# A change to a kernel

A Trainium2 kernel in Tile. Each change is traced through the code before it is run; then its result is given, and at the end why.

## The inputs

From the reference program:

~~~python
D_MODEL = 1024
BATCH = 1
SEQ = 512
DEPTH = 1
DEC_BATCH = 8
DEC_SEQ = 8
PAST_LEN = 4096
PAGE_SIZE = 128
SSM_INNER = D_MODEL
SSM_HEAD_DIM = 64
SSM_HEADS = SSM_INNER // SSM_HEAD_DIM
SSM_GROUPS = 2
SSM_STATE = 128
SSM_CONV = 4
SSM_CHUNK = 64
SSM_CONV_DIM = SSM_INNER + 2 * SSM_GROUPS * SSM_STATE
ML_HEADS = 4
ML_V_DIM = D_MODEL // ML_HEADS
ML_QK_DIM = ML_V_DIM // 2
ML_INNER = ML_HEADS * ML_V_DIM
ML_QK_WIDTH = ML_HEADS * ML_QK_DIM
ML_CHUNK = 64
MIX_WIDTH = SSM_INNER + ML_INNER
IN_WIDTH = SSM_INNER + SSM_CONV_DIM + SSM_HEADS + 2 * ML_QK_WIDTH + ML_INNER + 2 * ML_HEADS + ML_INNER
N_MEM = 256
X_HEADS = 4
X_HEAD_DIM = D_MODEL // X_HEADS
X_WIDTH = X_HEADS * X_HEAD_DIM
FFN_HIDDEN = ((8 * D_MODEL + 3 * 256 - 1) // (3 * 256)) * 256
EPS = 1e-6
kernel_name = 'hymba_ssd_mlstm_memxattn_step'
~~~

The reference program's inputs, by name, type and shape:

~~~text
x_prompt: float32 [1, 512, 1024]
x_sample: float32 [8, 8, 1024]
mem_prompt: float32 [1, 256, 1024]
state_ssm: float32 [1, 8, 16, 64, 128]
state_conv: float32 [1, 8, 3, 1536]
state_mlstm_c: float32 [1, 8, 4, 128, 256]
state_mlstm_n: float32 [1, 8, 4, 128]
state_mlstm_m: float32 [1, 8, 4]
cache_mem_k: float32 [1, 8, 256, 4, 256]
cache_mem_v: float32 [1, 8, 256, 4, 256]
g_pre_mix: float32 [1, 1024]
w_in: float32 [1, 1024, 5656]
conv_w: float32 [1, 4, 1536]
conv_b: float32 [1, 1536]
dt_bias: float32 [1, 16]
a_log: float32 [1, 16]
d_skip: float32 [1, 16]
g_ssm_out: float32 [1, 1024]
b_igate: float32 [1, 4]
b_fgate: float32 [1, 4]
g_mlstm_out: float32 [1, 1024]
w_out: float32 [1, 2048, 1024]
g_post_mix: float32 [1, 1024]
g_mem: float32 [1, 1024]
w_mem_k: float32 [1, 1024, 1024]
w_mem_v: float32 [1, 1024, 1024]
g_pre_x: float32 [1, 1024]
w_xq: float32 [1, 1024, 1024]
w_xo: float32 [1, 1024, 1024]
g_post_x: float32 [1, 1024]
g_pre_ffn: float32 [1, 1024]
w_gate: float32 [1, 1024, 2816]
w_up: float32 [1, 1024, 2816]
w_down: float32 [1, 2816, 1024]
g_post_ffn: float32 [1, 1024]
~~~

## The kernel

This version passes the check below. Parts that the changes do not touch are left out, as marked.

~~~python
from contextlib import ExitStack
import ml_dtypes
import numpy as np
import concourse.bacc as bacc
import concourse.bass as bass
import concourse.tile as tile
from concourse import mybir
from concourse.bass_utils import run_bass_kernel_spmd
F32 = mybir.dt.float32
F32R = mybir.dt.float32r
BF16 = mybir.dt.bfloat16
AF = mybir.ActivationFunctionType
ALU = mybir.AluOpType
AX = mybir.AxisListType
PSUM = bass.MemoryType.PSUM
P = 128
T = 576
TP = 512
TS = 64
NB = 8
KT = 8
# ... lines 22 to 24 left out
HALVES = [(0, 256), (256, 320)]
HCHUNKS = [CHUNKS[:2], CHUNKS[2:]]
EHALVES = [(0, 288), (288, 288)]
ECHUNKS = [[(0, 128), (128, 128), (160, 128)], [(288, 128), (416, 128), (448, 128)]]
NFFN = 22
CB = 603
CS = 515
# ... lines 32 to 88 left out
CUT = 512
# ... lines 90 to 94 left out
def build(nc, tc, ctx, I, O):
    V, A, G, S, TE = nc.vector, nc.scalar, nc.gpsimd, nc.sync, nc.tensor
    mm = TE.matmul
    cp = ctx.enter_context(tc.tile_pool(name="const", bufs=1))
    wp = ctx.enter_context(tc.tile_pool(name="weights", bufs=1))
# ... lines 100 to 106 left out
    def SL(slot, name, dt=F32, shape=(P, KT, T)):
        return big.tile(list(shape), dt, name=name, tag="s%d" % slot, bufs=1)
    def GP(name="g"):
        return pg.tile([P, 512], F32, name=name, tag="g")
    def MP(name="m"):
# ... lines 112 to 131 left out
    loads = []
    def split_w(src, n=1024, cut=CUT, acc=False, pool=None, to=None, raw=None):
        if raw is None:
            raw = wp.tile([P, 1024], F32, name="raw", tag="raw", bufs=2)
        loads.append(S.dma_start(raw[:, :n], src))
        if to:
            split(*to, raw[:, :n])
            return to
        hi, lo = [(pool or wp).tile([P, 1024], F32R, name=k, tag=k, bufs=NWX if pool else 3) for k in ("whi", "wlo")]
        A.copy(hi[:, :n], raw[:, :n])
        for e, a, b in ((V, 0, cut), (G, cut, n)):
            if b > a and e is G and acc:
                A.activation(lo[:, a:b], hi[:, a:b].bitcast(F32), AF.Copy, scale=-1.0)
                G.dma_start(lo[:, a:b], src[:, a:b], accum_op=ALU.add)
            elif b > a:
                e.tensor_tensor(lo[:, a:b], raw[:, a:b], hi[:, a:b].bitcast(F32), op=ALU.subtract)
        return hi, lo
    def split(hi, lo, src, eng=None):
        A.copy(hi, src)
        (eng or V).tensor_tensor(lo, src, hi.bitcast(F32), op=ALU.subtract)
    def gemm(ps, units, xh, xl, t0, n, k0=0, k1=None, order=None):
# ... lines 153 to 160 left out
    def gemm2(units, xh, xl, evac, name, halves=(0, 1), alloc=None, order=None, parts=HALVES):
        for i in halves:
            t0, n = parts[i]
            ps = (alloc or GP)(name)[:, :n]
            m = gemm(ps, units, xh, xl, t0, n, order=order)
            evac(t0, n, ps)
        return m
    def act(t):
        return lambda k, t0, n: t[:, k, t0:t0 + n]
# ... lines 170 to 172 left out
        ps = (alloc or BP)("ps_ss")
# ... lines 174 to 186 left out
        V.tensor_tensor(a, y, y, op=ALU.mult)
        V.scalar_tensor_tensor(a, a, -0.5, v, op0=ALU.mult, op1=ALU.mult)
        rops.append(V.scalar_tensor_tensor(r, a, 1.5, y, op0=ALU.add, op1=ALU.mult))
        return r
    def rstd_rows(rc, chunks, out, alloc=None):
        for c0 in range(0, len(chunks), 3):
# ... lines 193 to 212 left out
    def load_mem(hl, raw):
        for k in range(KT):
            A.activation(hl[:, 0, k, :], raw[:, k, :], AF.Copy, scale=PAR("g_mem", k))
            V.scalar_tensor_tensor(hl[:, 1, k, :], raw[:, k, :], PAR("g_mem", k), hl[:, 0, k, :].bitcast(F32),
                                   op0=ALU.mult, op1=ALU.subtract)
    stv = ExitStack()
    ml = stv.enter_context(tc.tile_pool(name="ml", bufs=1, reuse_waits="tile"))
    CT = ml.tile([P, 5, 104], F32, name="CT")
    cumst = ml.tile([80, T], BF16, name="cumst")
    sxst = ml.tile([68, T], BF16, name="sxst")
    mrow = ml.tile([4, TS], F32, name="mrow")
    ncum = ml.tile([P, 4, 16], F32, name="ncum")
    wend = ml.tile([P, 5, 16], F32, name="wend")
    decp = ml.tile([P, 4, 16], F32, name="decp")
    wendm = ml.tile([P, 5, 4], F32, name="wendm")
    scalem = ml.tile([P, 4, 4], F32, name="scalem")
    expnm = ml.tile([P, 4, 4], F32, name="expnm")
    xraw = SL(2, "xraw")
    uh = SL(3, "uh", F32R, (P, KT, 640))
    ul = SL(4, "ul", F32R)
    xs = SL(5, "xs")
    U, UL = act(uh), act(ul)
    rxb = ml.tile([P, T], F32, name="rxb")
    wz = ml.tile([P, 256], BF16, name="wz")
    V.memset(wz, 0.0)
    psw = MP("ps_warm")
    for _ in range(NWARM):
        mm(psw[:, 0:256], wz[:, 0:128], wz, start=True, stop=True, skip_group_check=True)
    S.dma_start(par, I["par"])
    wi = [[wp.tile([P, 1024], F32R, name=k, tag=k, bufs=3) for k in ("whi", "wlo")] for _ in range(2)]
    raws = [wp.tile([P, 1024], F32, name="raw", tag="raw", bufs=2) for _ in range(2)]
    for k in range(KT):
        if k % 2 == 0:
            c = slice(128 * k, 128 * k + 256)
            S.dma_start(raws[0][:, c], I["win"][1][:, c])
        S.dma_start(xraw[:, k, :], I["xT"][:, k, :])
        if k % 2 == 0:
            S.dma_start(raws[1][:, c], I["win"][2][:, c])
            split(wi[0][0][:, c], wi[0][1][:, c], raws[0][:, c])
        uhk = A.activation(uh[:, k, 0:T], xraw[:, k, :], AF.Copy, scale=PAR("g_pre", k))
        ulk = V.scalar_tensor_tensor(ul[:, k, :], xraw[:, k, :], PAR("g_pre", k), uh[:, k, 0:T].bitcast(F32),
                                     op0=ALU.mult, op1=ALU.subtract)
        if k % 2 == 0:
            split(wi[1][0][:, c], wi[1][1][:, c], raws[1][:, c])
    S.dma_start(c32, I["c32"])
    S.dma_start(c16, I["c16"])
    ps0 = [[GP("ps_in")[:, :n] for _, n in HALVES], [GP("ps_in")[:, :256], MP("ps_in")[:, :320]]]
# ... lines 260 to 267 left out
    with tc.issue_after(uhk.ins), tc.issue_after(ulk.ins):
        w2 = split_w(I["win"][3], cut=1024)
    st = ExitStack()
    sp = st.enter_context(tc.tile_pool(name="startp", bufs=1, reuse_waits="tile"))
    ssqx = sp.tile([P, 640], F32, name="ssqx")
    G.memset(ssqx[:, T:640], 1.0)
    with tc.high_priority(offset=300), tc.issue_after(uhk.ins), tc.issue_after(ulk.ins):
        for k in range(KT):
            last = add_sq(sp, ssqx, xraw[:, k, :], k)
    ps0.append([MP("ps_in")[:, :n] for _, n in HALVES])
    gemm(ps0[2][0], [(*w2, KT)], U, UL, 0, 256)
    stop = gemm(ps0[2][1], [(*w2, KT)], U, UL, 256, 320, 0, NSS)
    with tc.issue_after(stop.ins), tc.high_priority(offset=300):
        rx = rstd_cols([ssqx], CHUNKS, "rx")
    with tc.issue_after(ssq_mm[-1].ins):
        gemm(ps0[2][1], [(*w2, KT)], U, UL, 256, 320, NSS, KT)
    with tc.issue_after(last[0].ins):
# ... lines 285 to 287 left out
    with tc.issue_after(last[0].ins), tc.issue_after(last[1].ins):
        w3 = split_w(I["win"][4], cut=1024)
    ps0.append([BP("ps_in")[:, :256], None])
    stop = gemm(ps0[3][0], [(*w3, KT)], U, UL, 0, 256)
    with tc.issue_after(stop.ins), tc.high_priority(offset=300):
        rstd_rows(rx, CHUNKS, rxb)
    st.close()
    def in_tile(i, evac, cut=CUT):
        if i < 5:
            for (t0, n), ps in zip(HALVES, ps0[i - 1]):
                if ps is None:
                    ps = GP("ps_in")[:, :n]
                    with tc.issue_after(rows[-1].ins):
                        gemm(ps, [(*w3, KT)], U, UL, t0, n)
                evac(t0, n, xs[:, 5 + i, t0:t0 + n] if i < 3 else ps)
        else:
            with tc.issue_after(pows[0].ins), tc.issue_after(rops[0].ins):
# ... lines 305 to 311 stand in the diff
    bc = bcp.tile([P, 4, T], F32, name="bc")
    cdup = bcp.tile([16, 2, TS], F32, name="cdup")
    stgp = ExitStack()
    gp_ = stgp.enter_context(tc.tile_pool(name="gates", bufs=1, reuse_waits="tile"))
    xg = gp_.tile([68, T], F32, name="xg", tag="xg")
    gb = cp.tile([P, 1], F32, name="gb")
    mcol = cp.tile([P, 1], F32, name="mcol")
# ... lines 319 to 321 left out
    def gate_tile():
        with tc.issue_after(rops[0].ins):
            hi, lo = split_w(I["win"][0], cut=1024)
        h3, l3 = [w.rearrange("p (k c) -> p k c", c=P) for w in (hi, lo)]
        V.tensor_copy(h3[:, :, 64:104], l3[:, :, 0:40])
        for t0, n in HALVES:
            ps = GP("ps_in")[:, :n]
            for k in range(KT):
                mm(ps[0:104, :], h3[:, k, 0:104], U(k, t0, n), start=k == 0, stop=k == KT - 1, skip_group_check=True)
                mm(ps[0:40, :], h3[:, k, 0:40], UL(k, t0, n), start=False, stop=k == KT - 1, skip_group_check=True)
# ... lines 332 to 335 left out
            A.activation(xc, xc, AF.Identity, bias=gb[0:40, :], scale=C32("sgn")[0:40, :])
    st = ExitStack()
    cv = st.enter_context(tc.tile_pool(name="conv", bufs=1, reuse_waits="tile"))
    convo = cv.tile([P, 12, 27], F32, name="convo")
    cst = cv.tile([P, 12, NB, 3], F32, name="cst")
    S.dma_start(cst, I["convst"])
    def conv_tile(j, dst):
        cb = cv.tile([P, 604], F32, name="cb", tag="cb", bufs=2)
        G.memset(cb[:, 0:3], 0.0)
        sm = cb[:, CS:CB].rearrange("p (b t) -> p b t", t=11)
        G.tensor_copy(sm[:, :, 0:3], cst[:, j, :, :])
        def ev(t0, n, ps):
            V.tensor_tensor(cb[:, 3 + t0:259 + t0], ps[:, 0:256], rxb[:, t0:t0 + 256], op=ALU.mult)
            if t0:
                V.tensor_tensor(sm[:, :, 3:11], ps[:, 256:320].rearrange("p (b t) -> p b t", t=8),
# ... lines 351 to 353 left out
        G.tensor_copy(convo[:, j, 3:27].rearrange("p (b t) -> p b t", t=3), sm[:, :, 8:11])
        e = V
        ac = cv.tile([P, 604], F32, name="ac", tag="ac", bufs=2)
        A.activation(ac[:, 0:600], cb[:, 0:600], AF.Identity, scale=PAR("convw", 4 * j), bias=PAR("convb", j))
# ... lines 358 to 363 left out
    qk = SL(1, "qk")
    def qk_tile(j):
        in_tile(13 + j, lambda t0, n, ps: V.scalar_tensor_tensor(
            qk[:, j, t0:t0 + n], ps, float(P ** -0.5) if j < 4 else 1.0, rxb[:, t0:t0 + n], op0=ALU.mult, op1=ALU.mult))
# ... lines 368 to 374 left out
    S.dma_start(O["convo"], convo)
    st.close()
# ... lines 377 to 379 left out
    S.dma_start(rmask, I["rmask"])
    ig = row("ig")
    S.dma_start(ig[32:36, :], xg[36:40, :])
# ... lines 383 to 385 left out
    A.activation(e1, e1, AF.Exp, scale=-1.0)
    pl = row("pl", 36)
    V.tensor_scalar(pl, e1, L1P[9], None, op0=ALU.mult)
    for k in range(8, -1, -1):
        V.scalar_tensor_tensor(pl, pl, L1P[k], e1, op0=ALU.add, op1=ALU.mult)
    V.scalar_tensor_tensor(pl, x36, 0.0, pl, op0=ALU.max, op1=ALU.add)
# ... lines 392 to 394 left out
    V.tensor_tensor_scan(cum, rmask, la, 0.0, op0=ALU.mult, op1=ALU.add)
    r4 = slice(32, 36)
    r1 = row("r1", 100)
    with tc.issue_after(pows[0].ins):
        G.memset(r1, 0.0)
# ... lines 400 to 402 left out
    l2, gpr = row("l2", tag="e1"), row("gpr", tag="rmask")
# ... lines 404 to 419 left out
    r2 = row("r2", 4, tag="i2")
# ... lines 421 to 432 left out
        V.tensor_tensor(d1, src, bt, op=ALU.subtract)
        V.tensor_copy(bt, d1)
        A.copy(st_[32:32 + n, :], bt)
        V.tensor_tensor(d1, d1, bt, op=ALU.subtract)
# ... lines 437 to 468 left out
    st = ExitStack()
    sd = st.enter_context(tc.tile_pool(name="ssd", bufs=1, reuse_waits="tile"))
    maskp4 = C16("maskp").unsqueeze(1).to_broadcast([P, 4, P])
    def ssd_prompt(g):
        Bt, Ct = bc[:, g, :], bc[:, 2 + g, :]
        ps = MP("ps_bt")
# ... lines 475 to 478 left out
        ps = MP("ps_cb")
        for c in range(4):
            mm(ps[:, c * P:(c + 1) * P], Bt[:, c * P:(c + 1) * P], Ct[:, c * P:(c + 1) * P], start=True, stop=True,
               skip_group_check=True)
# ... lines 483 to 553 left out
    sd = st2.enter_context(tc.tile_pool(name="ssds", bufs=1, side="right", reuse_waits="tile"))
# ... lines 555 to 559 left out
        ps = BP("ps_xts")
# ... lines 561 to 564 left out
    ps = BP("ps_bts")
# ... lines 566 to 579 left out
    for g in range(2):
# ... lines 581 to 588 left out
        G.tensor_tensor(lm, lm, masks8, op=ALU.add)
# ... lines 590 to 593 left out
        for h in range(8):
            k, j = h % 2, (8 * g + h) // 2
            mm(psi[64 * k:64 * k + 64, j * TS:(j + 1) * TS], xdts[:, 8 * g + h, :], lm[:, h, :], start=True, stop=True,
               skip_group_check=True)
# ... lines 598 to 600 left out
    ps = BP("ps_eg")
# ... lines 602 to 630 left out
    ps = BP("ps_yt")
# ... lines 632 to 639 left out
    zp = stv.enter_context(tc.tile_pool(name="zp", bufs=1, reuse_waits="tile"))
# ... lines 641 to 649 left out
        for c0 in range(0, len(chunks), 2):
# ... lines 651 to 681 left out
    st = ExitStack()
    mp_ = st.enter_context(tc.tile_pool(name="mlp", bufs=1, reuse_waits="tile"))
# ... lines 684 to 691 left out
        V.tensor_tensor(d, d, ex, op=ALU.max)
# ... lines 693 to 696 left out
        V.tensor_tensor(v, d, d, op=ALU.mult)
        V.tensor_tensor(v, v, ss, op=ALU.mult)
        V.tensor_scalar(v, v, 1.0 / 256.0, EPS, op0=ALU.mult, op1=ALU.add)
        G.tensor_tensor(yy, v, C32("nhalf")[:, :n4], op=ALU.pow)
        V.tensor_tensor(a, yy, yy, op=ALU.mult)
        V.scalar_tensor_tensor(a, a, -0.5, v, op0=ALU.mult, op1=ALU.mult)
        V.scalar_tensor_tensor(a, a, 1.5, yy, op0=ALU.add, op1=ALU.mult)
        V.tensor_tensor(a, a, d, op=ALU.mult)
        return a
    for h in range(4):
# ... lines 707 to 718 left out
        for c in range(4):
            mm(pss[:, c * P:(c + 1) * P], k[:, c * P:(c + 1) * P], q[:, c * P:(c + 1) * P], start=True, stop=True,
               skip_group_check=True)
        V.tensor_tensor(dm, dm, pss, op=ALU.mult)
# ... lines 723 to 748 left out
        for dv in range(2):
# ... lines 750 to 752 left out
            A.copy(qk[:, 4 * dv + h, 0:TP], pst)
    st2 = ExitStack()
    ms = st2.enter_context(tc.tile_pool(name="mls", bufs=1, side="right", reuse_waits="tile"))
    psb = BP("ps_ds")
    pb3 = psb[:, 0:256].rearrange("p (h t) -> p h t", h=4)
    for h in range(4):
        mm(psb[:, h * TS:(h + 1) * TS], sel[:68, h:h + 1].to_broadcast([68, P]), sxst[:, TP:T], start=h == 0, stop=h == 3,
           skip_group_check=True)
    es = ms.tile([P, 4, TS], F32, name="es")
    A.activation(es, pb3, AF.Exp)
    masks4 = C16("masks")[:TS, :].unsqueeze(1).to_broadcast([TS, 4, TS])
    ds_ = ms.tile([TS, 4, TS], F32, name="ds_")
    V.tensor_tensor(ds_, pb3[:TS], CT[:TS, 4, 64:68].unsqueeze(2).to_broadcast([TS, 4, TS]), op=ALU.add)
    G.tensor_tensor(ds_, ds_, masks4, op=ALU.add)
    A.activation(ds_, ds_, AF.Exp)
    pss = BP("ps_ss")
    for h in range(4):
        mm(pss[:TS, h * TS:(h + 1) * TS], qk[:, 4 + h, TP:T], qk[:, h, TP:T], start=True, stop=True, skip_group_check=True)
# ... lines 771 to 773 left out
    for b in range(NB):
        G.tensor_tensor(qpad[:, :, b, (b % 4) * 8:(b % 4) * 8 + 8], qk[:, 0:4, TP + 8 * b:TP + 8 * b + 8],
                        es[:, :, 8 * b:8 * b + 8], op=ALU.mult)
    psk = BP("ps_ks")
    for h in range(4):
        TE.transpose(psk[:TS, h * P:(h + 1) * P], qk[:, 4 + h, TP:T], ident)
    kws = ms.tile([TS, 4, P], F32, name="kws")
    V.tensor_tensor(kws, psk[:TS, :].rearrange("p (h k) -> p h k", h=4),
                    wendm[:TS, 4, :].unsqueeze(2).to_broadcast([TS, 4, P]), op=ALU.mult)
    for hb in range(2):
        r = slice(32 * hb, 32 * hb + 32)
        kst, vst = stacks(ms, kws.rearrange("p h k -> p (h k)"), vts.rearrange("p h k -> p (h k)"), hb)
        psn = BP("ps_nh")
        for h in range(4):
            mm(psn[32 * h:32 * h + 32, 0:257], ds_[r, h, r], vt[4][r, h, 0:257], start=True, stop=False,
               tile_position=(32 * hb, 32 * h), skip_group_check=True)
        for b in range(4):
            bb = 4 * hb + b
            c0 = ms.tile([P, 4, 258], F32, name="c0", tag="t4", bufs=3)
            S.dma_start(c0, I["c0"][bb])
            for h in range(4):
                mm(psn[32 * h:32 * h + 32, 0:257], qpad[:, h, bb, :], c0[:, h, 0:257], start=False, stop=b == 3,
                   skip_group_check=True)
            km = ms.tile([96, 512], F32R, name="km", tag="km", bufs=1)
            A.activation(km, kst.bitcast(F32), AF.Copy, scale=C32("bmask")[:96, b:b + 1])
            cn = c0
            for h in range(4):
                ps = BP("ps_cu")
                mm(ps[:, 0:258], km[:, h * P:(h + 1) * P], vst[:, h * 258:(h + 1) * 258], start=True, stop=True)
                V.scalar_tensor_tensor(cn[:, h, :], c0[:, h, :], es[:, h, 8 * bb + 7:8 * bb + 8], ps[:, 0:258],
                                       op0=ALU.mult, op1=ALU.add)
            S.dma_start(O["cs"][bb], cn)
# ... lines 806 to 808 left out
        V.tensor_tensor(m4, C32("m4")[:4, :].rearrange("p (h t) -> p h t", h=4),
                        mrow[:, r].unsqueeze(1).to_broadcast([4, 4, 32]), op=ALU.mult)
# ... lines 811 to 813 left out
        A.activation(ex, psx[:, 0:1], AF.Exp, scale=-1.0)
# ... lines 815 to 820 left out
        A.copy(qk[:, :, TP + 32 * hb:TP + 32 * hb + 32], pst[:, 0:256].rearrange("p (d t) -> p d t", d=8))
    st2.close()
    st.close()
    def tmp():
        return ml.tile([P, 512], F32, name="tmp", tag="tmp", bufs=2)
    def z_evac(j):
        def ev(t0, n, ps):
            t = tmp()[:, 0:n]
            V.tensor_tensor(ps, ps, rxb[:, t0:t0 + n], op=ALU.mult)
            A.activation(t, ps, AF.Tanh, scale=0.5)
# ... lines 831 to 833 left out
            add_sq(None, ssqg[j // 4], yj, j % 4, n, t0=t0, q=t)
        return ev
    ssqg = [zp.tile([P, 640], F32, name="ssqg%d" % g) for g in range(2)]
    for g in range(2):
        G.memset(ssqg[g][:, T:640], 1.0)
    for j in range(8):
        in_tile(21 + j, z_evac(j))
# ... lines 841 to 846 stand in the diff
    def gn_stats(g):
        gn_rc[g] = ssqg[g], rstd_cols([ssqg[g]], CHUNKS, "rg%d" % g, 512.0, GP)
    def gn_apply(g):
        rb, rc = gn_rc[g]
        rb = rb[:, 0:T]
# ... lines 852 to 858 stand in the diff
    def og_evac(j):
        def ev(t0, n, ps):
            t = tmp()[:, 0:n]
            V.tensor_tensor(t, ps, rxb[:, t0:t0 + n], op=ALU.mult)
            A.activation(t, t, AF.Tanh, scale=0.5)
            hm = qk[:, 4 * (j % 2) + j // 2, t0:t0 + 256]
            V.scalar_tensor_tensor(hm, t[:, 0:256], 1.0, hm, op0=ALU.add, op1=ALU.mult)
            if t0:
                G.tensor_copy(ogs[:, j, :], t[:, 256:320])
        return ev
    GN = {0: lambda: gn_stats(0), 1: lambda: gn_stats(1), 2: lambda: gn_apply(0), 4: lambda: gn_apply(1)}
    for j in range(8):
# ... lines 871 to 886 stand in the diff
    pn.append(ctx.enter_context(tc.tile_pool(name="pn", bufs=1, space=PSUM, reuse_waits="tile")))
    def ssq_tile(name):
        ssq = ph.tile([P, 640], F32, name=name, tag="ssq", bufs=2)
        G.memset(ssq[:, T:640], 1.0)
        return ssq
    def post_rstd(i, ssq, rb, name):
        return rstd_rows(rstd_cols([ssq], HCHUNKS[i], name, alloc=B0), HCHUNKS[i], rb, B0)
    def post_add(i, f, x, rb, js=range(8), pool=True):
        t0, n = HALVES[i]
        c = slice(t0, t0 + n)
# ... lines 897 to 900 left out
    def pre_parts(i, x, h_, l_, gain, js=range(8)):
        t0, n = HALVES[i]
        c = slice(t0, t0 + n)
        for j in js:
            A.activation(h_[:, j, c], x[:, j, c], AF.Copy, scale=PAR(gain, j))
            V.scalar_tensor_tensor(l_[:, j, c], x[:, j, c], PAR(gain, j), h_[:, j, c].bitcast(F32),
                                   op0=ALU.mult, op1=ALU.subtract)
    def pre_sums(i, x, ssq, js=range(8)):
        t0, n = HALVES[i]
# ... lines 910 to 919 left out
    def weights(key, src, n=1024, pool=None, cut=CUT, acc=False):
# ... lines 921 to 925 left out
        kept.append((key, split_w(src, n, cut, acc, pool)))
# ... lines 927 to 929 left out
    f = SL(5, "f_mix")
    st = ExitStack()
    at = st.enter_context(tc.tile_pool(name="attn", bufs=1, reuse_waits="tile"))
# ... lines 933 to 935 left out
    evs, ahead = [], []
    def presplit(n):
        while ahead:
            n_, c, t_ = ahead.pop(0)
            h_ = at.tile([P, 1024], F32R, name="preh", tag="prh", bufs=1)
            with tc.issue_after(evs[-1].ins):
                A.copy(h_[:, c], t_[:, c])
            V.tensor_tensor(t_[:, c], t_[:, c], h_[:, c].bitcast(F32), op=ALU.subtract)
            G.dma_start(pre[:, n_, c], t_[:, c])
        for _ in range(n):
            n_ = turns.pop(0)
            k, j = PRE[n_]
            c = slice(512 if j == 5 else 0, 1024)
            t_ = at.tile([P, 1024], F32, name="prel", tag=("pr", "prl", "mv")[n_ % 3], bufs=1)
            G.dma_start(t_[:, c], I[{"xo": "wxo", "g": "wgate", "u": "wup"}[k]][j][:, c])
# ... lines 951 to 967 stand in the diff
            V.scalar_tensor_tensor(memh[:, 1, k, :], memraw[:, k, :], PAR("g_mem", k), memh[:, 0, k, :].bitcast(F32),
                                   op0=ALU.mult, op1=ALU.subtract)
            add_sq(ph, ssqm, memraw[:, k, :], k, 256)
    rmem = {}
    def memory_norm():
        rmem[0] = rstd_cols([ssqm], CHUNKS[:2], "rmem", alloc=B1)
        rstd_rows(rmem[0], CHUNKS[:2], rmem_b, B1)
    def o2_evac(j):
        def ev(t0, n, ps):
            fj = f[:, j, t0:t0 + n]
            V.tensor_tensor(fj, fj, ps, op=ALU.add)
            add_sq(ph, ssq, fj, j, n, t0=t0)
            evs.append(A.activation(fj, fj, AF.Copy, scale=PAR("g_pmix", j)))
# ... lines 981 to 1008 stand in the diff
    with tc.issue_after(m.ins):
        rc = rstd_cols([ssq], HCHUNKS[1], "po1", alloc=B0)
# ... lines 1011 to 1027 stand in the diff
            V.tensor_tensor(mo[:, kk, :], ps, rmem_b, op=ALU.mult)
            split(mk[:, 0, kk, :], mk[:, 1, kk, :], mo[:, kk, :], None if ws else G)
        S.dma_start(O["mk"][:, 2 * h:2 * h + 2, :], mo)
# ... lines 1031 to 1037 stand in the diff
            split(mv[:, 0], mv[:, 1], mo)
            S.dma_start(O["mv"][:, :, h * 256:(h + 1) * 256], mo)
        m = gemm_tok(I["wmv"][h], mem_act(0), mem_act(1), CHUNKS[:2], ev, units=ws)
# ... lines 1041 to 1047 stand in the diff
        def ev(t0, n, ps):
            c = slice(t0, t0 + 256)
            A.copy(qh[:, j, c], ps[:, 0:256])
            V.tensor_tensor(ql[:, j, c], ps[:, 0:256], qh[:, j, c].bitcast(F32), op=ALU.subtract)
            if t0:
# ... lines 1053 to 1067 stand in the diff
                t = 2 * tp + t2
                o = pss[:, t2 * 256:(t2 + 1) * 256]
                for kk in range(2):
                    j = 2 * h + kk
                    a_, b_ = qh[:, j, t * P:(t + 1) * P], ql[:, j, t * P:(t + 1) * P]
                    mm(o, a_, mk[:, 0, kk, :], start=kk == 0, stop=False, skip_group_check=True)
                    mm(o, b_, mk[:, 0, kk, :], start=False, stop=False, skip_group_check=True)
                    mm(o, a_, mk[:, 1, kk, :], start=False, stop=kk == 1, skip_group_check=True)
            V.reduce_max(mx[:, 2 * tp:2 * tp + 2], pss.rearrange("p (a m) -> p a m", a=2), axis=AX.X)
            V.tensor_tensor(mx[:, 2 * tp:2 * tp + 2], mx[:, 2 * tp:2 * tp + 2], nscol[:, 2 * tp:2 * tp + 2], op=ALU.mult)
            for t2 in range(2):
                t = 2 * tp + t2
                A.activation(pr[:, t, :], pss[:, t2 * 256:(t2 + 1) * 256], AF.Exp, scale=scol[:, t:t + 1],
                             bias=mx[:, t:t + 1], accum_out=sm[:, t:t + 1])
            c2 = slice(2 * tp, 2 * tp + 2)
            V.reciprocal(sm[:, c2], sm[:, c2])
            (V if tp else G).tensor_tensor(pr[:, c2], pr[:, c2], sm[:, c2].unsqueeze(2).to_broadcast([P, 2, 256]),
                                           op=ALU.mult)
        return pr
    def attn_values(h, pr, mv):
        prh = at.tile([P, 2, 512], F32R, name="prh", tag="prh", bufs=1)
        prl = at.tile([P, 2, 512], F32R, name="prl", tag="prl", bufs=1)
        for m in range(2):
            pst = MP("ps_pt")
            for t in range(4):
                TE.transpose(pst[:, t * P:(t + 1) * P], pr[:, t, m * P:(m + 1) * P], ident)
            split(prh[:, m, :], prl[:, m, :], pst)
        for dv in range(2):
            j = 2 * h + dv
            pso = MP("ps_ov")
            cc = slice(dv * P, (dv + 1) * P)
# ... lines 1099 to 1102 left out
            split(oh[:, j, 0:TP], ol[:, j, 0:TP], pso)
    kv = [s5[:, 1024 * i:1024 * i + 1024] for i in range(3)]
    turn = [0]
    def cached(src):
        t_ = kv[turn[0] % len(kv)].rearrange("p (h m) -> p h m", h=4)
        turn[0] += 1
        S.dma_start(t_, src)
        return t_
    def pick(dst, hb, src, lhs, name):
        for pair in range(2):
            ps = (B0, B1)[pair](name)
            for b2 in range(2):
                b = 2 * pair + b2
                o = ps[:, 256 * b2:256 * b2 + 256]
                for d in range(2):
                    t_ = cached(src[4 * hb + b, :, d])
                    for h in range(4):
                        mm(o[32 * h:32 * h + 32, :], lhs(h, d), t_[:, h, :], start=d == 0, stop=d == 1,
                           skip_group_check=True)
            for b2 in range(2):
                b = 2 * pair + b2
                o = ps[:, 256 * b2:256 * b2 + 256]
                if b == 0:
                    V.tensor_scalar(dst, o, C32("bmask")[:, 0:1], None, op0=ALU.mult)
                else:
                    V.scalar_tensor_tensor(dst, o, C32("bmask")[:, b:b + 1], dst, op0=ALU.mult, op1=ALU.add)
# ... lines 1129 to 1136 stand in the diff
        V.reciprocal(sm, sm)
        V.tensor_scalar(pr, pr, sm, None, op0=ALU.mult)
        pst = (B0, B1)[hb]("ps_pts")
        for m in range(2):
            TE.transpose(pst[:, m * P:(m + 1) * P], pr[:, m * P:(m + 1) * P], ident)
        A.copy(pt, pst[:, 0:256])
    def attn_samples_v(hb):
        pt, ot = s5[:, 3584 + 256 * hb:3840 + 256 * hb], s5[:, 4096 + 256 * hb:4352 + 256 * hb]
        tt = slice(TP + 32 * hb, TP + 32 * hb + 32)
        pick(ot, hb, I["vc"], lambda h, m: pt[:, m * P + 32 * h:m * P + 32 * h + 32], "ps_os")
# ... lines 1147 to 1153 left out
        V.tensor_tensor(ol4, p4, oh4.bitcast(F32), op=ALU.subtract)
    mk, m = mem_key(3, wm[:2])
    with tc.issue_after(m.ins):
        rc = rstd_cols([ssq], HCHUNKS[0], "po0", alloc=B0)
    mv, m = mem_value(3, wm[2:])
    with tc.issue_after(m.ins):
# ... lines 1160 to 1169 left out
    with tc.issue_after(m.ins):
        rc2[1] = rstd_cols([ssq2], HCHUNKS[1], "p21", alloc=B1)
    m = xq(5, 1)
    with tc.issue_after(m.ins):
        rstd_rows(rc2[1], HCHUNKS[1], rb2, B1)
    m = xq(6, 1)
    with tc.issue_after(m.ins):
        rc2[0] = rstd_cols([ssq2], HCHUNKS[0], "p20", alloc=B1)
    m = xq(7, 1)
    with tc.issue_after(m.ins):
# ... lines 1180 to 1182 left out
    V.tensor_tensor(qsm, qsm, rb2[:, TP:T].unsqueeze(1).to_broadcast([P, 8, TS]), op=ALU.mult)
    last = None
    for h in range(3, -1, -1):
        xq(2 * h + 1, 0)
        xq(2 * h, 0)
        if last:
            mk = mem_key(h)
            attn_values(*last)
        pr = attn_scores(h, mk)
# ... lines 1192 to 1199 left out
    st.close()
    bx = ctx.enter_context(tc.tile_pool(name="bx", bufs=1, reuse_waits="tile"))
    wxs = ExitStack()
    wx = wxs.enter_context(tc.tile_pool(name="wx", bufs=1, reuse_waits="tile"))
    f = SL(4, "f_xo")
    ssq = ssq_tile("ssqxo")
    def xo(j, i, pool=None):
        t0, n = EHALVES[i]
        ps, w = GP("ps_xo")[:, :n], weights(("xo", j), I["wxo"][j], pool=pool, cut=1024)
        def step(k0, k1):
# ... lines 1210 to 1213 left out
            return m, A.activation(f[:, j, t0:t0 + n], ps, AF.Copy, scale=PAR("g_postx", j))
        return step
    u3h = SL(3, "u3h", F32R)
    u3l = SL(5, "u3l", F32R)
# ... lines 1218 to 1222 left out
    E = [slice(t0, t0 + n) for t0, n in EHALVES]
# ... lines 1224 to 1230 left out
        W[key] = wp.tile([P, 1024], F32, name="raw", tag="raw", bufs=2)
        S.dma_start(W[key], src)
    def cast(key, low, pool=None):
        hi, lo = [(pool or wp).tile([P, 1024], F32R, name=k, tag=k, bufs=NWX if pool else 3) for k in ("whi", "wlo")]
# ... lines 1235 to 1243 left out
    def product(key, bank, i, k, xh, xl, order=None):
        t0, n = EHALVES[i]
# ... lines 1246 to 1250 left out
        ps = alloc("ps_ss")
        for c, (t0, _) in enumerate(ECHUNKS[i]):
# ... lines 1253 to 1260 left out
        V.tensor_tensor(a, y, y, op=ALU.mult)
        V.scalar_tensor_tensor(a, a, -0.5, v, op0=ALU.mult, op1=ALU.mult)
        V.scalar_tensor_tensor(r, a, 1.5, y, op0=ALU.add, op1=ALU.mult)
        R[name] = r
    def root_rows(name, i, alloc):
        ps = alloc("ps_rb")
        for c, (t0, n) in enumerate(ECHUNKS[i]):
# ... lines 1268 to 1280 left out
        V.tensor_tensor(c, c, o, op=ALU.add)
# ... lines 1282 to 1304 left out
        ps = B[("xo", j), 1]
# ... lines 1306 to 1313 left out
    for n_, j in enumerate(XO1):
# ... lines 1315 to 1358 left out
    for n_, (key, p) in enumerate(order):
# ... lines 1360 to 1368 left out
        V.tensor_tensor(out, a, b, op=ALU.subtract)
    blocks = {}
    def parts(n_):
        k = 5 if n_ < 3 else 1
        if k not in blocks:
            blocks[k] = bx.tile([P, 16, 288], F32R, name="b5", tag="b5") if k == 5 else SL(1, "b1", F32R, (P, 16, 288))
        return [blocks[k][:, 4 * m:4 * m + 4, :] for m in ((2, 3), (0, 1), (0, 1), (2, 3))[n_ - 1]]
# ... lines 1376 to 1379 left out
        V.tensor_tensor(lo, src, hi.bitcast(F32), op=ALU.subtract)
# ... lines 1381 to 1383 left out
    for n_, p, q, src in ((3, 17.95, 18.8, B12), (4, 18.85, 19.25, B21), (1, 21.05, 21.45, B11), (2, 21.5, 22.3, B22)):
# ... lines 1385 to 1391 left out
    class Pair:
        def __init__(s, j, up, hh, hl):
            s.j, s.up, s.hh, s.hl = j, up, hh, hl
            s.src = I["wup" if up else "wgate"]
            s.r1 = wp.tile([P, 1024], F32, name="raw", tag="raw", bufs=2)
            S.dma_start(s.r1, s.src[j])
        def load(s):
            s.r2 = fp.tile([P, 1024], F32, name="rawx", tag="rawx", bufs=2)
            S.dma_start(s.r2, s.src[s.j + 1])
            s.l1 = fp.tile([P, 1024], F32R, name="wacc", tag="wacc", bufs=2)
            s.low(s.l1, s.r1, s.j)
        def low(s, out, raw, j, c=slice(0, 1024)):
# ... lines 1404 to 1408 left out
        def high1(s):
            s.h1 = wp.tile([P, 1024], F32R, name="whi", tag="whi", bufs=3)
# ... lines 1411 to 1414 left out
        def parts2(s):
            s.h2, s.l2 = [wp.tile([P, 1024], F32R, name=k, tag=k, bufs=3) for k in ("whi", "wlo")]
# ... lines 1417 to 1420 left out
        def place3(s):
            s.h3, s.l3 = [wp.tile([P, 1024], F32R, name=k, tag=k, bufs=3) for k in ("whi", "wlo")]
# ... lines 1423 to 1429 left out
        def factor(s, w):
            if w == 6:
                return s.h4, K3(s.l3[:, LB])
            t_ = [getattr(s, k + "123"[w // 2]) for k in "hl"]
# ... lines 1434 to 1438 left out
        def bank(s):
            return (MP if s.up else GP)("ps_u" if s.up else "ps_g")[:, :288]
        def mul(s, ps, w, b, start=True):
            fh, fl = s.factor(w)
            for k in range(4):
                wh, wl = fh[:, k, :], fl[:, k, :]
                mm(ps, wh, b[0][:, k, :], start=start and k == 0, stop=False, skip_group_check=True)
                mm(ps, wh, b[1][:, k, :], start=False, stop=False, skip_group_check=True)
                m = mm(ps, wl, b[0][:, k, :], start=False, stop=k == 3, skip_group_check=True)
            return m
        def done(s, a, i, ps, more=None):
# ... lines 1450 to 1455 left out
            if more is not None:
                t_ = ct[:, 1, :]
# ... lines 1458 to 1462 left out
        def early(s):
            s.x, y = s.bank(), s.bank()
            s.mul(s.x, 0, b11)
            c = cc[:, 0:288]
            A.copy(c, s.x)
            s.mul(y, 1, b21)
            s.done(0, 0, y, c)
        def mid(s):
            s.mul(s.x, 2, parts(2), False)
            s.c2, c3 = ct[:, 0, :], cc[:, 288:576]
            s.ev2 = A.copy(s.c2, s.x)
            s.z = s.bank()
            s.mul(s.z, 3, parts(1))
            s.mul(s.x, 4, parts(3), False)
            s.ev3 = A.copy(c3, s.x)
            s.done(1, 1, s.z, c3)
        def late(s):
            s.mul(s.x, 5, parts(4), False)
            s.done(1, 0, s.x)
            s.mul(s.z, 6, b22, False)
            s.done(0, 1, s.z, s.c2)
# ... lines 1484 to 1498 left out
        t0, n = HALVES[i]
        return gemm(ps, [(*w, nk)], act(hh), act(hl), t0, n, k0, k1)
    def down_chunk(c, nk, order, last, w_of, evac):
        ps, n1 = {}, nk - 2
# ... lines 1503 to 1506 left out
        for n_, (j, i) in enumerate(order[:3]):
# ... lines 1508 to 1510 left out
        for n_, (j, i) in enumerate(order):
# ... lines 1512 to 1515 left out
        t0, n = HALVES[i]
        A.copy(f2[:, j, t0:t0 + n], ps)
    def ev_add(n_, j, i, ps, m):
        t0, n = HALVES[i]
        V.tensor_tensor(f2[:, j, t0:t0 + n], f2[:, j, t0:t0 + n], ps, op=ALU.add)
    pp = []
    for n_ in range(2):
        at_(14.0 + n_ / 10, lambda n_: pp.append(Pair(4, n_, *H)), n_)
    for p, n_, step in ((19.05, 0, "load"), (19.1, 1, "load"), (21.9, 0, "sums"), (22.05, 0, "high1"), (22.6, 0, "diffs"),
                        (23.0, 0, "place3"), (23.05, 0, "parts2"), (23.9, 1, "sums"), (24.1, 0, "parts3"),
                        (24.45, 0, "parts4"), (24.48, 0, "early"), (24.97, 1, "high1"), (25.0, 0, "mid"),
                        (25.4, 1, "diffs"), (26.05, 1, "parts2"), (26.48, 1, "early"), (27.5, 0, "late"),
                        (28.05, 1, "place3"), (28.1, 1, "parts3"), (28.45, 1, "parts4"), (28.5, 1, "mid")):
        at_(p, lambda n_, step: getattr(pp[n_], step)(), n_, step)
    plan.sort()
    with tc.manual_schedule(engines={TE.engine, A.engine, V.engine, G.engine, S.engine}):
# ... lines 1532 to 1535 left out
        fp = ctx.enter_context(tc.tile_pool(name="ffn", bufs=1, reuse_waits="tile"))
        gt = fp.tile([P, 8, 288], F32, name="gt")
        sw = fp.tile([P, 1024], F32, name="sw")
# ... lines 1539 to 1558 left out
    def w_of(j):
        if j not in kept:
            src = I["wdown"][j, :, 2048:2816]
            raw = fp.tile([P, 1024], F32, name="rawx", tag="rawx", bufs=2) if j % 2 else None
# ... lines 1563 to 1565 left out
        t0, n = HALVES[i]
        fj = f2[:, j, t0:t0 + n]
        V.tensor_tensor(fj, fj, ps, op=ALU.add)
        e = add_sq(ph, ssqf, fj, n_, n, t0=t0)
        A.activation(fj, fj, AF.Copy, scale=PAR("g_postffn", j))
# ... lines 1571 to 1577 left out
        n, ps = len(chunks), B0("ps_ss")
        for c, (t0, _) in enumerate(chunks):
# ... lines 1580 to 1588 left out
        V.tensor_tensor(a, y, y, op=ALU.mult)
        V.scalar_tensor_tensor(a, a, -0.5, v, op0=ALU.mult, op1=ALU.mult)
        V.scalar_tensor_tensor(r, a, 1.5, y, op0=ALU.add, op1=ALU.mult)
# ... lines 1592 to 1594 left out
        for c, (t0, n) in enumerate(HCHUNKS[1]):
# ... lines 1596 to 1602 left out
        V.tensor_tensor(fj, fj, tail[j], op=ALU.add)
# ... lines 1604 to 1606 left out
        A.activation(fj, fj, AF.Copy, scale=PAR("g_postffn", j))
# ... lines 1608 to 1612 left out
        V.tensor_tensor(c, c, o, op=ALU.add)
# ... lines 1614 to 1626 left out
    parts = [(c, d) for c in range(2) for d in range(2)]
# ... lines 1628 to 1633 left out
    def x_rows(i):
        if i % 2 == 0:
            xr.append(wp.tile([P, 2, 4, P], F32, name="raw", tag="raw", bufs=2))
# ... lines 1637 to 1643 left out
        V.scalar_tensor_tensor(o, ft[i], rc, o, op0=ALU.mult, op1=ALU.add)
# ... lines 1645 to 1647 left out
        (A if i in (1, 3) else S).dma_start(O["y0"][c, :, 4 * d:4 * d + 4, :], xt[i][0])
# ... lines 1649 to 1676 left out
def pack(inp):
# ... lines 1678 to 1719 left out
    c0 = np.zeros((NB, P, 4, 258), f)
    c0[..., 0:256] = i["state_mlstm_c"][0].transpose(0, 2, 1, 3)
    c0[..., 256] = i["state_mlstm_n"][0].transpose(0, 2, 1)
# ... lines 1723 to 1730 left out
def unpack(r):
    y = np.concatenate([r["y0"].reshape(256, 1024), r["y1"].transpose(2, 1, 0).reshape(320, 1024)], 0)
    mk = r["mk"].transpose(2, 1, 0).reshape(1, 1, 256, 4, 256)
# ... lines 1734 to 1746 left out
def kernel(**inputs):
    arrays = pack(inputs)
    nc = bacc.Bacc("TRN2", target_bir_lowering=False, num_devices=1)
    I = {k: nc.dram_tensor(k, v.shape, mybir.dt.from_np(v.dtype), kind="ExternalInput").ap() for k, v in arrays.items()}
# ... lines 1751 to 1756 left out
~~~

## The check

Each version is built for the chip and then run in the instruction-level simulator with its race detector on. The run must end, and the outputs must be finite and agree with the reference within bounds. A version can fail by a data race, a semaphore race, a deadlock, NaN or inf, wrong values, a read of memory that it has not written, or a refusal by the build. The simulator fills memory that was never written with NaN and refuses most reads of bytes that still belong to an earlier tile. Tile gives a tile its slot at its first write; tiles of one tag take their slots in the order in which the code first writes them, while other ready work may be reordered; a deadlock over slots is found when the kernel is built. The race detector takes semaphore waits and drains, with what follows from them, as order. Queue order serves between TensorE's matmuls and transposes, except in the row-tile case below; on another engine it does not order a compute instruction's write after an earlier compute instruction's read, whatever the distance. It also counts as data races, when nothing orders them, two engines on one PSUM bank and 32-partition quadrant, reads included; two matmuls from different row tiles of one tiling mode into one bank and quadrant; and two Pool instructions in which different Q7 cores both read or both write the same 16 partitions, the cores being counted from each operand's start partition. A wait on an engine's compute instruction covers its earlier compute instructions. Most reads of SBUF or PSUM bytes last written under another tensor's name are refused, padding included.

## Change 1, to the kernel above

~~~diff
--- before.py
+++ after.py
@@ -305,7 +305,7 @@
                 w = split_w(I["win"][i], cut=cut, acc=True)
             gemm2([(*w, KT)], U, UL, evac, "ps_in")
     vts = ml.tile([P, 4, 258], F32, name="vts")
-    ghalf = ml.tile([P, KT], F32, name="ghalf")
+    ghalf = cp.tile([P, KT], F32, name="ghalf")
     V.tensor_scalar(ghalf, PAR("g_ml"), 0.5, None, op0=ALU.mult)
     stb = ExitStack()
     bcp = stb.enter_context(tc.tile_pool(name="bcp", bufs=1, reuse_waits="tile"))
@@ -841,6 +841,8 @@
     big0 = ctx.enter_context(tc.tile_pool(name="big0", bufs=1, side="right", reuse_waits="tile"))
     def SL0(name, dt=F32R):
         return big0.tile([P, KT, T], dt, name=name, tag="s0", bufs=1)
+    wk = ExitStack()
+    wq = wk.enter_context(tc.tile_pool(name="wq", bufs=1, side="right", reuse_waits="tile"))
     mixs_h = SL0("mixs_h")
     mixs_l = SL(2, "mixs_l", F32R)
     gn_rc = {}
@@ -852,7 +854,16 @@
         rstd_rows(rc, CHUNKS, rb, GP)
         for j in range(4 * g, 4 * g + 4):
             V.scalar_tensor_tensor(y[:, j, :], y[:, j, :], PAR("g_ssm", j), rb, op0=ALU.mult, op1=ALU.mult)
-            split(mixs_h[:, j, :], mixs_l[:, j, :], y[:, j, :])
+        if g == 0:
+            split(*ablock(0, 0), Y[0][0])
+            G.tensor_tensor(Y[0][0], Y[0][1], Y[0][0], op=ALU.subtract)
+            split(*ablock(0, 1), Y[0][0])
+    EH = [slice(t0, t0 + n) for t0, n in EHALVES]
+    Y = [[y[:, 4 * k:4 * k + 4, c] for c in EH] for k in range(2)]
+    def ablock(k, i):
+        return [t_[:, 4 * k:4 * k + 4, EH[i]] for t_ in (mixs_h, mixs_l)]
+    def cblock(k, i):
+        return [t_[:, 4 * k:4 * k + 4, EH[i]] for t_ in (mixm_h, mixm_l)]
     mixm_h = SL(3, "mixm_h", F32R)
     mixm_l = SL(4, "mixm_l", F32R)
     ogs = ml.tile([P, KT, TS], F32, name="ogs")
@@ -871,16 +882,10 @@
         in_tile(29 + j, og_evac(j))
         if j in GN:
             GN[j]()
-    for j in range(8):
-        hm = qk[:, 4 * (j % 2) + j // 2, 0:TP]
-        A.activation(mixm_h[:, j, 0:TP], hm, AF.Copy, scale=ghalf[:, j:j + 1])
-        V.scalar_tensor_tensor(mixm_l[:, j, 0:TP], hm, ghalf[:, j:j + 1], mixm_h[:, j, 0:TP].bitcast(F32),
-                               op0=ALU.mult, op1=ALU.subtract)
     o4 = ogs.rearrange("p (h d) t -> p h d t", d=2)
     for d in range(2):
-        V.scalar_tensor_tensor(o4[:, :, d], o4[:, :, d], 1.0, qk[:, 4 * d:4 * d + 4, TP:T], op0=ALU.add, op1=ALU.mult)
-    V.tensor_tensor(ogs, ogs, ghalf.unsqueeze(2).to_broadcast([P, KT, TS]), op=ALU.mult)
-    split(mixm_h[:, :, TP:T], mixm_l[:, :, TP:T], ogs)
+        hm = qk[:, 4 * d:4 * d + 4, TP:T]
+        V.scalar_tensor_tensor(hm, o4[:, :, d], 1.0, hm, op0=ALU.add, op1=ALU.mult)
     stv.close()
     ph = ctx.enter_context(tc.tile_pool(name="rows", bufs=1, reuse_waits="tile"))
     spb.close()
@@ -951,17 +956,99 @@
             ahead.append((n_, c, t_))
     turns = list(range(len(PRE)))
     memh = at.tile([P, 2, KT, 256], F32R, name="memhl")
-    memraw = SL(1, "memraw", F32, (P, KT, 256))
     rmem_b = at.tile([P, 256], F32, name="rmem_b")
     ssqm, ssq = ssq_tile("ssqm"), ssq_tile("ssqo")
-    for j in range(8):
-        gemm2([(*split_w(I["wout"][j, 0], cut=1024), KT)], act(mixs_h), act(mixs_l),
-              lambda t0, n, ps: evs.append(A.copy(f[:, j, t0:t0 + n], ps)), "ps_o1")
-        presplit(1 if j else 2)
-        if j > 3:
-            k2 = slice(2 * j - 8, 2 * j - 6)
-            with tc.issue_after(loads[-1].ins):
-                S.dma_start(memraw[:, k2, :], I["memT"][:, k2, :])
+    class Mix:
+        def __init__(s, j):
+            s.j = j
+            s.r1 = wp.tile([P, 1024], F32, name="raw", tag="raw", bufs=2)
+            s.r2 = wq.tile([P, 1024], F32, name="rawx", tag="rawx", bufs=2)
+            for m, r in enumerate((s.r1, s.r2)):
+                loads.append(S.dma_start(r, I["wout"][j + m, 0]))
+            s.h1, s.l1 = s.parts()
+            split(s.h1, s.l1, s.r1)
+            t_ = wq.tile([P, 1024], F32, name="sw", tag="sw")
+            G.tensor_tensor(t_[:, QB], s.r2[:, QA], s.r2[:, QB], op=ALU.add)
+            G.tensor_tensor(t_[:, QA], t_[:, QB], s.r1[:, QA], op=ALU.subtract)
+            s.h2, s.l2 = s.parts()
+            split(s.h2, s.l2, t_)
+            G.tensor_tensor(s.r2[:, QA], s.r1[:, QA], s.r2[:, QA], op=ALU.subtract)
+            s.h3, s.l3 = s.parts()
+            split(s.h3, s.l3, s.r2)
+            G.tensor_tensor(s.r1[:, QB], s.r1[:, QB], t_[:, QA], op=ALU.subtract)
+            s.h4, s.l4 = [wq.tile([P, 512], F32R, name=k, tag=k) for k in ("h4", "l4")]
+            split(s.h4, s.l4, s.r1[:, QB])
+        def parts(s):
+            return [wp.tile([P, 1024], F32R, name=k, tag=k, bufs=3) for k in ("whi", "wlo")]
+        def bank(s):
+            return (MP if s.j % 4 else GP)("ps_o1")[:, :288]
+        def mul(s, ps, w, b, start=True):
+            fh, fl = ((s.h1, s.l1), (s.h2, s.l2), (s.h3, s.l3), (s.h4, s.l4))[w // 2]
+            c0 = 4 * (w % 2)
+            for k in range(4):
+                c = slice((c0 + k) * P, (c0 + k + 1) * P)
+                mm(ps, fh[:, c], b[0][:, k, :], start=start and k == 0, stop=False, skip_group_check=True)
+                mm(ps, fh[:, c], b[1][:, k, :], start=False, stop=False, skip_group_check=True)
+                m = mm(ps, fl[:, c], b[0][:, k, :], start=False, stop=k == 3, skip_group_check=True)
+            return m
+        def out(s, a, i):
+            return f[:, s.j + a, EH[i]]
+        def keep(s, a, i, ps):
+            evs.append(A.copy(s.out(a, i), ps))
+        def plus(s, a, i, ps):
+            V.tensor_tensor(s.out(a, i), s.out(a, i), ps, op=ALU.add)
+        def early(s):
+            s.x, z = s.bank(), s.bank()
+            s.mul(s.x, 0, ablock(0, 0))
+            s.keep(0, 0, s.x)
+            s.mul(z, 1, ablock(1, 0))
+            s.plus(0, 0, z)
+        def mid(s):
+            s.mul(s.x, 2, cblock(1, 0), False)
+            s.keep(0, 1, s.x)
+            s.z = s.bank()
+            s.mul(s.z, 3, ablock(0, 1))
+            s.mul(s.x, 4, cblock(1, 1), False)
+            s.keep(1, 1, s.x)
+            s.plus(1, 1, s.z)
+        def late(s):
+            s.mul(s.x, 5, cblock(0, 1), False)
+            s.keep(1, 0, s.x)
+            s.mul(s.z, 6, ablock(1, 1), False)
+            s.plus(0, 1, s.z)
+    QA, QB = slice(0, 512), slice(512, 1024)
+    def mixm(k, i):
+        for j in range(4 * k, 4 * k + 4):
+            hm, g_ = qk[:, 4 * (j % 2) + j // 2, EH[i]], ghalf[:, j:j + 1]
+            h_, l_ = mixm_h[:, j, EH[i]], mixm_l[:, j, EH[i]]
+            A.activation(h_, hm, AF.Copy, scale=g_)
+            V.scalar_tensor_tensor(l_, hm, g_, h_.bitcast(F32), op0=ALU.mult, op1=ALU.subtract)
+    split(*ablock(1, 0), Y[1][0])
+    V.tensor_tensor(Y[0][0], Y[1][1], Y[0][0], op=ALU.subtract)
+    split(*cblock(1, 0), Y[0][0])
+    G.tensor_tensor(Y[1][0], Y[1][0], Y[0][0], op=ALU.subtract)
+    V.tensor_tensor(Y[0][1], Y[1][1], Y[0][1], op=ALU.subtract)
+    split(*cblock(1, 1), Y[0][1])
+    pr_ = [Mix(0)]
+    pr_[0].early()
+    split(*cblock(0, 1), Y[1][0])
+    split(*ablock(1, 1), Y[1][1])
+    pr_.append(Mix(2))
+    pr_[1].early()
+    presplit(2)
+    pr_[0].mid()
+    pr_[0].late()
+    pr_[1].mid()
+    mixm(0, 0)
+    for n_ in (2, 3):
+        presplit(2)
+        pr_.append(Mix(2 * n_))
+        pr_[n_].early()
+        pr_[n_ - 1].late()
+        pr_[n_].mid()
+    presplit(2)
+    mixm(1, 0)
+    mixm(1, 1)
     def memory(ks):
         for k in ks:
             A.activation(memh[:, 0, k, :], memraw[:, k, :], AF.Copy, scale=PAR("g_mem", k))
@@ -981,28 +1068,40 @@
         return ev
     def out2(j, i):
         return gemm2([(*weights(("o", j), I["wout"][j, 1], cut=1024), KT)], act(mixm_h), act(mixm_l), o2_evac(j), "ps_o2", [i])
-    x = SL(1, "x1")
-    S.dma_start(x[:, 0:4, :], I["xT"][:, 0:4, :])
-    S.dma_start(x[:, 4:8, :], I["xT"][:, 4:8, :])
-    u2h = SL(3, "u2h", F32R)
-    u2l = SL(4, "u2l", F32R)
     rb, rb2 = rb_tile("po_rb"), rb_tile("p2_rb")
     ssq2 = ssq_tile("ssq2")
-    wmh, wml = SL0("wmh").rearrange("p k t -> p (k t)"), SL(2, "wml", F32R).rearrange("p k t -> p (k t)")
-    wm = [(wmh[:, 1024 * i:1024 * i + 1024], wml[:, 1024 * i:1024 * i + 1024]) for i in range(4)]
     def wm_split(i):
         split_w(I["wmk"][6 + i] if i < 2 else I["wmv"][3][:, i - 2, :], to=wm[i])
     def chain2(i, js):
         for j in js:
             post_add(i, f, x, rb, [j], False)
             pre_parts(i, x, u2h, u2l, "g_prex", [j])
-    for j in range(4):
+    out2(0, 0)
+    pr_[3].late()
+    out2(1, 0)
+    mixm(0, 1)
+    wk.close()
+    memraw = SL(1, "memraw", F32, (P, KT, 256))
+    for k in range(0, 8, 2):
+        with tc.issue_after(loads[-1].ins):
+            S.dma_start(memraw[:, k:k + 2, :], I["memT"][:, k:k + 2, :])
+    out2(0, 1)
+    out2(1, 1)
+    presplit(2)
+    wmh, wml = SL0("wmh").rearrange("p k t -> p (k t)"), SL(2, "wml", F32R).rearrange("p k t -> p (k t)")
+    wm = [(wmh[:, 1024 * i:1024 * i + 1024], wml[:, 1024 * i:1024 * i + 1024]) for i in range(4)]
+    wm_split(0)
+    wm_split(1)
+    for j in range(2, 4):
         out2(j, 1)
         out2(j, 0)
         presplit(j < 3)
-        memory(range(2 * j, 2 * j + 2))
+        memory(range(4 * j - 8, 4 * j - 4))
         wm_split(j)
     memory_norm()
+    x = SL(1, "x1")
+    S.dma_start(x[:, 0:4, :], I["xT"][:, 0:4, :])
+    S.dma_start(x[:, 4:8, :], I["xT"][:, 4:8, :])
     for j in range(4, 8):
         out2(j, 1)
     m = out2(7, 0)
@@ -1011,17 +1110,20 @@
     m = out2(6, 0)
     with tc.issue_after(m.ins):
         rstd_rows(rc, HCHUNKS[1], rb, B0)
+    u2h = SL(3, "u2h", F32R)
+    u2l = SL(4, "u2l", F32R)
     chain2(1, range(0, 4))
     out2(5, 0)
     chain2(1, range(4, 8))
     out2(4, 0)
     rc2 = {}
+    aq = st.enter_context(tc.tile_pool(name="attn2", bufs=1, reuse_waits="tile"))
     s5 = SL(5, "kva", F32, (P, 4608))
     def mem_act(i):
         return lambda k, t0, n: memh[:, i, k, t0:t0 + n]
     def mem_key(h, ws=None):
-        mk = at.tile([P, 2, 2, 256], F32R, name="mk", tag="mk", bufs=1)
-        mo = at.tile([P, 2, 256], F32, name="mko", tag="mo", bufs=2)
+        mk = aq.tile([P, 2, 2, 256], F32R, name="mk", tag="mk", bufs=1)
+        mo = aq.tile([P, 2, 256], F32, name="mko", tag="mo", bufs=2)
         for kk in range(2):
             ps = GP("ps_mk")[:, 0:256]
             m = gemm(ps, [(*(ws[kk] if ws else split_w(I["wmk"][2 * h + kk])), KT)], mem_act(0), mem_act(1), 0, 256)
@@ -1031,7 +1133,7 @@
         return (mk, m) if ws else mk
     def mem_value(h, ws=None):
         mv = at.tile([P, 2, 2, 256], F32R, name="mv", tag="mv", bufs=1)
-        mo = at.tile([P, 2, 256], F32, name="mvo", tag="mo", bufs=2)
+        mo = aq.tile([P, 2, 256], F32, name="mvo", tag="mo", bufs=2)
         def ev(_, ps):
             for c in range(2):
                 A.activation(mo[:, c, :], ps[:, c * 256:(c + 1) * 256], AF.Copy, scale=rmem[0][:, c:c + 1])
@@ -1041,7 +1143,7 @@
         return (mv, m) if ws else mv
     qh = SL0("qh")
     ql = SL(2, "ql", F32R)
-    qsm = at.tile([P, 8, TS], F32, name="qsm")
+    qsm = aq.tile([P, 8, TS], F32, name="qsm")
     def xq(j, i):
         return gemm2([(*weights(("xq", j), I["wxq"][j], cut=1024 if i else CUT), KT)], act(u2h), act(u2l), q_evac(j), "ps_xq", [i])
     def q_evac(j):
@@ -1053,15 +1155,15 @@
                 A.copy(qsm[:, j, :], ps[:, 256:320])
         return ev
     oh, ol = qh, ql
-    scol = at.tile([P, 4], F32, name="scol")
-    nscol = at.tile([P, 4], F32, name="nscol")
+    scol = aq.tile([P, 4], F32, name="scol")
+    nscol = aq.tile([P, 4], F32, name="nscol")
     def score_cols(i):
         V.tensor_scalar(scol[:, 2 * i:2 * i + 2], rc2[i][:, 0:2], 1.0 / 16.0, None, op0=ALU.mult)
         V.tensor_scalar(nscol[:, 2 * i:2 * i + 2], rc2[i][:, 0:2], -1.0 / 16.0, None, op0=ALU.mult)
     def attn_scores(h, mk):
         pr = at.tile([P, 4, 256], F32, name="pr", tag="pr", bufs=1)
-        mx = at.tile([P, 4], F32, name="mx", tag="mx", bufs=2)
-        sm = at.tile([P, 4], F32, name="sm", tag="sm", bufs=2)
+        mx = aq.tile([P, 4], F32, name="mx", tag="mx", bufs=2)
+        sm = aq.tile([P, 4], F32, name="sm", tag="sm", bufs=2)
         for tp in range(2):
             pss = MP("ps_at")
             for t2 in range(2):
@@ -1129,8 +1231,8 @@
     def attn_samples_k(hb):
         pr, pt = s5[:, 3072 + 256 * hb:3328 + 256 * hb], s5[:, 3584 + 256 * hb:3840 + 256 * hb]
         pick(pr, hb, I["kc"], lambda h, d: qsm[:, 2 * h + d, 32 * hb:32 * hb + 32], "ps_sa")
-        mx = at.tile([P, 1], F32, name="mxs")
-        sm = at.tile([P, 1], F32, name="sms")
+        mx = aq.tile([P, 1], F32, name="mxs")
+        sm = aq.tile([P, 1], F32, name="sms")
         V.reduce_max(mx, pr, axis=AX.X)
         V.tensor_scalar(mx, mx, -1.0 / 16.0, None, op0=ALU.mult)
         A.activation(pr, pr, AF.Exp, scale=1.0 / 16.0, bias=mx, accum_out=sm)
~~~

### Trace

**Step 1. Hunks, in order.**
- `ghalf` moves from pool `ml` to `cp`.
- A right-side pool `wq` opens after `big0`.
- `gn_apply` stops splitting every `y` row. For g == 0 it splits two blocks and forms a difference in place. `EH`, `Y`, `ablock` and `cblock` appear.
- The `mixm` build after the og loop goes. The sample part is now gated in place in `qk`.
- The wout GEMM becomes class `Mix` (seven products per pair of row tiles), using tags whi, wlo, raw, rawx, sw, h4, l4, PSUM GP/MP, `f`, and new `presplit` calls.
- `x`, `u2h`, `u2l`, `wmh`, `wml` and `memraw` are created later. The out2 loop is reordered with other `presplit` counts.
- Several `at` tiles move to a pool `aq`, opened later.

**Step 2. Is the algebra right?** Name r1 = (A11 | A12), r2 = (A21 | A22), and Y[k][i] = B(k+1)(i+1).
- Weights: `t_[:, QB]` = A21+A22 = S1; `t_[:, QA]` = S1−A11 = S2; `r2[:, QA]` = A11−A21 = S3; `r1[:, QB]` = A12−S2 = S4.
- Activations: ablock(0,0) = B11; ablock(0,1) = B12−B11 = T1; ablock(1,0) = B21; cblock(1,0) = B22−T1 = T2; `Y[1][0]` = B21−T2 = −T4, in cblock(0,1); cblock(1,1) = B22−B12 = T3; ablock(1,1) = B22.
- `early`: C11 = A11·B11 + A12·B21.
- `mid`: x adds S2·T2 and is kept as (0,1); z = S1·T1; x adds S3·T3 and is kept as (1,1), plus z. C22 is right.
- `late`: x adds A22·(−T4), giving C21; z adds S4·B22 and is added to (0,1), giving C12.

All four blocks are Winograd's, signs included.

**Step 3. Indices in `mul`.** w = 0, 3 and 6 give `w // 2` = 0, 1, 3 and c0 = 0, 4, 0. For w = 6 the slices end at 512, the width of h4. Each moving operand is [128, 288], and 288 × 4 = 1152 bytes fits one 2 KiB bank. Each chain opens with `start=start and k == 0`; x is read in between and then accumulated with start=False. The Trainium skill's PSUM page allows a synchronised read of a partial sum in mid-group and says last_mm has no effect. Tile supplies that synchronisation through tracked dependences. Closed.

**Step 4. Slots for the weights.** Mix(0) takes all three whi buffers. Mix(2).h1 needs pr0's h1, last read in `early`, which is issued earlier. Mix(2).h2 needs pr0's h2, read in `mid`; Mix(2).h3 needs w = 4, 5 of `mid` and `late`. Neither pr0.mid nor pr0.late needs anything of Mix(2), and other ready work may pass the waiting split. Mix(6).h2 and h3 likewise wait on pr_[2].mid and pr_[2].late, which do not depend on Mix(6). No cycle. Rawx holds two; sw, h4 and l4 hold one each, released by Mix's own splits and subtractions or by `late`.

PSUM: j = 0, 4 use GP and j = 2, 6 use MP. Only neighbouring pairs overlap, so they lie in different tags. `ps0` in the passing code holds three GP and three MP tiles at once, enough for x and two z's. `out2(0, 0)` takes GP while pr_[3] holds MP.

**Step 5. Is `y` still there when read after `f` and `stv.close()`?** The allocation of `y` is in left-out lines. If it shares slot 5 with `f`, the first write of `f` is `keep(0, 0, ...)`, and `split(*cblock(0, 1), Y[1][0])` comes later in the code. Those reads do not depend on `f`, so they can issue first, release the slot, and let `f` in. If `y` lies in a pool that `stv` closes, no printed line decides it. This remains a risk, not a finding.

**Step 6. `mixm` rows and `qk`.** mixm(0,0) writes cblock(0,0), which no T block uses. mixm(1,0) and mixm(1,1) overwrite T2 and T3 after pr_[3].mid; mixm(0,1) overwrites −T4 after pr_[3].late. `out2(0, 0)` reads columns 0 to 255 of all eight rows, written by mixm(0,0) and (1,0). `out2(0, 1)` reads 256 to 575, which follow mixm(0,1) and (1,1). The row index 4*(j % 2) + j // 2 equals 4d + h for j = 2h + d, so the in-place sample gating matches. `ghalf` outlives `stv` in `cp`. `memraw` takes slot 1 after the last `qk` read, and `x` is written after `memory` has consumed chunks 0 to 3 at j = 2 and 4 to 7 at j = 3. Closed.

**Step 7. `presplit` counts.** The function pops one of `turns = list(range(len(PRE)))` per unit, loads that weight, and on the next call writes `G.dma_start(pre[:, n_, c], t_[:, c])`. Does the new code still cover every entry?
- Before: `presplit(1 if j else 2)` over eight j gives 2 + 7 = 9; `presplit(j < 3)` over j = 0..3 gives 1 + 1 + 1 + 0 = 3. Total 12. The pop is unguarded, so `PRE` has at least 12 entries, n_ = 0..11.
- After: `presplit(2)` following pr_[1].early, 2; the loop over (2, 3), 4; `presplit(2)` before mixm(1, 0), 2; `presplit(2)` after `out2(1, 1)`, 2; then over j = 2, 3, `presplit(j < 3)` gives 1 and 0. Total 11.

The running n_ values are 0,1 / 2,3 / 4,5 / 6,7 / 8,9 / 10 / none, and the final call only flushes n_ = 10. Entry 11 is neither loaded nor written into `pre`.

**Step 8. Does anything else supply entry 11?** `PRE` is not in the diff, so its length is unchanged. In the old code the last call with argument False is a pure flush, which marks the end of the list at 12. No other printed line calls `presplit`. The `pr`, `prl`, `prh` and `mv` tags are taken over by attention afterwards. The consumers of `pre` in the xo and FFN stages are left out and could in principle test what was written or call again, but they are unchanged and were written for twelve entries. An unconditional load of `pre[:, 11, ...]` reads DRAM that this version never writes.

**Step 9. The moved `aq` tiles.** `mk`, `mo`, `qsm`, `scol`, `nscol`, `mx` and `sm` are all created after `aq` opens, and `st.close()` closes it with `at`. The wq space ends at `wk.close()`, before `aq` opens. Totals cannot be formed from the printed lines.

**Step 10. Weighing.** The arithmetic, PSUM use and weight slots hold. The count of eleven against twelve is plain on printed lines and independent of schedule; its effect is met when the late stage loads the missing low part, a read of never-written memory. If NaN were caught only later, it would be the same fault in another guise. The place of `y` is the second risk. The forecast is a failure by an unwritten read.

Verdict before the run: it reads memory that it has not written, or goes out of bounds (chance of passing: 23 in 100).

### Result

The version produced NaN or inf.

~~~text
NonfiniteError: pre_4880 has 65536 nan elements, 100%
~~~

## Trying a fix

Step 7 found this fault. The NaN elements named for `pre_4880`, 65536 = 128 × 512, fit the `slice(512, 1024)` of an entry with `j == 5`, likely the dropped entry 11. A repair must load it before the last flush; the `j == 2` call can take both remaining entries.

~~~diff
--- before.py
+++ after.py
@@ -1096,5 +1096,5 @@
         out2(j, 1)
         out2(j, 0)
-        presplit(j < 3)
+        presplit(2 if j < 3 else 0)
         memory(range(4 * j - 8, 4 * j - 4))
         wm_split(j)
~~~

The calls now load 2 + 4 + 2 + 2 + 2 = 12 entries, and the call at `j == 3` still flushes 10 and 11. Entry 11 takes tag `mv`, whose entry 8 is stored earlier in the same call, so no slot cycle and no added space result. Unguarded `turns.pop(0)` is safe, since the passing kernel popped twelve. Remaining risk: a race or wrong value in the later stages, hidden until now by the NaN read. Chance of passing: 86 in 100.

The patched version passed the check.

The pass confirms that twelve entries suffice and that no race or wrong value was hidden behind the first fault. The patch adds one entry alone, entry 11 by the printed calls, so the NaN came from its absence. That this entry has `j == 5` is not confirmed, since `PRE` is left out. The patch cures the fault, gives up nothing of the change and adds no order beyond the missing entry's own load, split and store. The patched version was not run on a chip.

## Why change 1 failed

Each entry of `turns` needs one unit of `presplit` to load it and a later call to store it, so the units must add up to the entries that later code reads. The rule comes from the unguarded `turns.pop(0)` and the flush through `ahead`. Before the change, the fixed counts in the two loops kept the sum right.

On a chip (not run) the read would return whatever those bytes held, so a weight's low part could be wrong.

The trace in hindsight. The cause was right, but the forecast report was not: step 10 named "a read of never-written memory" as the failure, whereas the check reported NaN, which that step had allowed only as the same fault "caught only later". Step 7 decided the case, and its counts hold. Step 8's "reads DRAM" was a guess, since the allocation of `pre` and its readers are left out; its end of the list at 12 was an inference that the passing patched version supports. Step 5 rested on the left-out allocation of `y`; the patched version keeps those lines and passes, so that doubt is settled in the simulator.

To carry over. When a change reshapes loops that drain a work list through a helper with counts, add up the counts before and after, and ask who reads the entries left over.
